# A change to a kernel

A Trainium2 kernel in raw Bass. Each change is traced through the code before it is run; then its result is given, and at the end why.

## The inputs

From the reference program:

~~~python
D_MODEL = 1024
BATCH = 1
SEQ = 512
DEPTH = 2
DEC_BATCH = 8
DEC_SEQ = 8
PAST_LEN = 1024
PAGE_SIZE = 128
N_A_LAYERS = DEPTH // 2
N_B_LAYERS = DEPTH - N_A_LAYERS
D_RNN = D_MODEL
N_LRU_BLOCKS = 8
LRU_BLOCK = D_RNN // N_LRU_BLOCKS
CONV_WIDTH = 4
LRU_C = 8.0
N_HEADS = 8
HEAD_DIM = D_MODEL // (2 * N_HEADS)
V_DIM = 2 * HEAD_DIM
D_FF = 2816
ROPE_THETA = 10000.0
Q_BLOCK = 128
NORM_EPS = 1e-6
N_ADA = 9
kernel_name = "yoco_hawk_diff_attn_macaron_adaln"
~~~

The reference program's inputs, by name, type and shape:

~~~text
x_prompt: float32 [1, 512, 1024]
x_sample: float32 [8, 8, 1024]
c_prompt: float32 [1, 1024]
c_sample: float32 [8, 1024]
state_conv: float32 [1, 8, 3, 1024]
state_h: float32 [1, 8, 1024]
cache_k: float32 [80, 128, 8, 2, 64]
cache_v: float32 [80, 128, 8, 128]
page_table: int32 [8, 8]
ada_w: float32 [2, 1024, 9216]
ada_b: float32 [2, 9216]
norm_g: float32 [2, 3, 1024]
ffn_w_gu: float32 [2, 2, 1024, 5632]
ffn_w_d: float32 [2, 2, 2816, 1024]
a_w_in: float32 [1, 1024, 2048]
a_conv_w: float32 [1, 4, 1024]
a_conv_b: float32 [1, 1024]
a_w_rg: float32 [1, 8, 128, 128]
a_b_rg: float32 [1, 1024]
a_w_ig: float32 [1, 8, 128, 128]
a_b_ig: float32 [1, 1024]
a_lambda: float32 [1, 1024]
a_w_out: float32 [1, 1024, 1024]
kv_ada_w: float32 [1024, 2048]
kv_ada_b: float32 [2048]
kv_norm_g: float32 [1024]
w_kv: float32 [1024, 2048]
b_w_q: float32 [1, 1024, 1024]
b_lambda: float32 [1, 4, 64]
b_subln_g: float32 [1, 128]
b_w_o: float32 [1, 1024, 1024]
final_g: float32 [1024]
~~~

## The kernel

This version passes the check below. Parts that the changes do not touch are left out, as marked.

~~~python
from contextlib import ExitStack
import math
import numpy as np
import concourse.bass as bass
from concourse import mybir
F32 = mybir.dt.float32
F32R = mybir.dt.float32r
I32 = mybir.dt.int32
ALU = mybir.AluOpType
ACT = mybir.ActivationFunctionType
AXX = mybir.AxisListType.X
P = 128
D_MODEL = 1024
SEQ = 512
DEC_BATCH = 8
DEC_SEQ = 8
PAST_LEN = 1024
PAGE = 128
# ... lines 19 to 27 left out
KT = D_MODEL // P
FT = D_FF // P
S_TOK = DEC_BATCH * DEC_SEQ
T = SEQ + S_TOK
TH = T // 2
PB = SEQ - TH
NC_ = 1 + DEC_BATCH
N_PAGES = PAST_LEN // PAGE
PADS = CONV_W - 1
SEG = PADS + DEC_SEQ
TPAD = PADS + SEQ + DEC_BATCH * SEG
TC = TPAD - PADS
TCH = TC // 2
S0 = SEQ + PADS
# ... lines 42 to 47 stand in the diff
N_MOD_TILES = 2 * ADA_TILES + 2 * KT
CONST = {}
_at = 0
for _name, _n in (("ident", P), ("ones", P), ("cond", KT * NC_), ("ada_b", N_MOD_TILES), ("norm_g", 6 * KT),
                  ("kv_g", KT), ("final_g", KT), ("conv_w", KT * CONV_W), ("conv_b", KT), ("b_rg", KT), ("b_ig", KT),
                  ("lru_lambda", KT), ("subln_g", 1), ("lam_p", 4 * HEAD_DIM), ("st_conv", KT * DEC_BATCH * PADS),
                  ("st_h", KT * DEC_BATCH), ("cos", T), ("sin", T), ("causal", P), ("smask", DEC_BATCH * S_TOK),
                  ("comb", S_TOK), ("map0", 1), ("map1", 1), ("fold", NC_)):
# ... lines 56 to 66 left out
CREDITS = {"k_out0": 16, "k_out1": 16, "v_out0": 16, "v_out1": 16, "w_done": 2, "w_lo": 2, "s0_free": 2,
           "s1_free": 2, "ada_done": 2, "ada_rows": 2, "ada_evac": 2,
           "norm_p": 2, "norm_s": 2, "norm_lo": 4, "res_tmp": 1, "h_lo": 2, "mod_ready": 1,
           "rg_conv": NCV, "rg_scan": 2 * NSC, "rg_gate": NGA, "gates_done": 2, "rope_done": 2, "v_turned": 1,
# ... lines 71 to 73 left out
def trunk(nc, consts, xT, page_table, ada_w, w_gu, w_d8, w_d6, w_in, w_gate, w_out, w_kv, w_q, w_o, k_cache, v_cache,
# ... lines 75 to 77 left out
    count = {"u": 0, "ada": ADA_FIRST, "norm": 0, "stat": 1, "h": 0, "res": 0, "rope": 0}
# ... lines 79 to 84 left out
    def down(**more):
        stage("down", 4, row=0, **more)
# ... lines 87 to 89 left out
    def ffn(layer, which):
# ... lines 91 to 95 left out
        for c, tiles in enumerate(CHUNKS):
            has_ada = not (layer == 1 and which == 1)
            stage("up", tiles, src=w_gu[2 * layer + which], row=first, has_ada=has_ada)
            count["h"] += tiles
            count["ada"] += tiles if has_ada else 0
# ... lines 101 to 107 left out
    stage("rglru", 8, src=w_in, row=0)
# ... lines 109 to 112 left out
    stage("kv", 8, src=w_kv, row=0)
    count["rope"] += 8
    ffn(1, 0)
    mixer_norm(L1_TILE0 + 24, CONST["norm_g"][0] + 8 * 4, True)
    stage("q", 4, src=w_q, row=0)
    count["rope"] += 8
# ... lines 119 to 123 left out
    assert count["ada"] * 2 == N_MOD_TILES
    with ExitStack() as ctx:
        def sb(name, shape, dt=F32, where=None):
            return (where or ctx).enter_context(nc.sbuf_tensor(name, shape, dt))
        cst = sb("cst", [P, N_CONST])
        x = sb("x", [P, KT, T])
        raw = [sb(f"raw{j}", [P, UNIT]) for j in range(2)]
# ... lines 131 to 138 stand in the diff
        hf = [sb(f"hf{j}", [P, T]) for j in range(2)]
        nt = [sb(f"nt{j}", [P, T]) for j in range(2)]
        mt = [*hf, *sg]
        rstd = sb("rstd", [P, T])
        small = sb("small", [P, 256])
        s_tmp = small[:, 0:S_TOK]
        r_tmp = small[:, S_TOK:2 * S_TOK]
# ... lines 146 to 169 left out
        pt_sb = sb("pt_sb", [1, DEC_BATCH * N_PAGES], I32)
        conv_sb = sb("conv_sb", [P, KT, NC_, PADS])
        h_sb = sb("h_sb", [P, KT, NC_])
        region = {}
        def laid(key, below, *tensors):
            with ExitStack() as part:
                if below:
                    sb("below_" + key, [P, below], F32, part)
                for name, shape, dt in tensors:
                    region[name] = sb(name, shape, dt, part)
# ... lines 180 to 189 stand in the diff
             ("gw0", [P, 256], F32), ("gw1", [P, 256], F32))
        laid("rope", 4 * hh + 2 * UNIT, ("swapped", [P, T], F32), ("rope_a", [P, T], F32),
             ("rope_b", [P, T], F32))
        laid("rope_out", 2 * hh, ("rk0", [P, T], F32), ("rk1", [P, T], F32), ("vraw", [P, T], F32),
             ("vt0", [P, SEQ], F32), ("vt1", [P, SEQ], F32), ("vts0", [S_TOK, P], F32), ("vts1", [S_TOK, P], F32))
        laid("attention", 0, ("kr0", [P, 4, N_HEADS, PAGE], F32), ("kr1", [P, 4, N_HEADS, PAGE], F32),
             *[(f"vr{i}", [P, N_HEADS * P], F32) for i in range(4)],
             ("qs", [P, N_HEADS, S_TOK], F32), ("ks", [P, N_HEADS, S_TOK], F32),
             ("vs", [S_TOK, N_HEADS, P], F32))
        att0 = 8192 + 4096 + 2 * N_HEADS * S_TOK + N_HEADS * P
        laid("att_prompt", att0, ("qh0", [P, SEQ], F32), ("qh1", [P, SEQ], F32), ("kh0", [P, SEQ], F32),
             ("kh1", [P, SEQ], F32), ("vh0", [P, 4, P], F32), ("vh1", [P, 4, P], F32), ("pp0", [P, 2, SEQ], F32),
             ("pp1", [P, 2, SEQ], F32), ("oT", [P, N_HEADS, T], F32), ("qbd", [P, N_HEADS * 144], F32),
             ("probs", [P, PAST_LEN + S_TOK], F32))
        laid("subln", 0, *[(f"sq{j}", [P, T], F32) for j in range(4)],
# ... lines 205 to 212 stand in the diff
        swapped, rope_a, rope_b = R["swapped"], R["rope_a"], R["rope_b"]
        rk, vraw, vt, vts = [R["rk0"], R["rk1"]], R["vraw"], [R["vt0"], R["vt1"]], [R["vts0"], R["vts1"]]
        kr, vr = [R["kr0"], R["kr1"]], [R[f"vr{i}"] for i in range(4)]
        oT, qs, ks, vs = R["oT"], R["qs"], R["ks"], R["vs"]
        qh, kh, vh = [R["qh0"], R["qh1"]], [R["kh0"], R["kh1"]], [R["vh0"], R["vh1"]]
        pp, att, attT = [R["pp0"], R["pp1"]], nt[0][:, 0:SEQ], nt[1][:, 0:SEQ]
        sq, rs = [R[f"sq{j}"] for j in range(4)], [R[f"rs{j}"] for j in range(N_HEADS)]
        qbd, probs, cmat, aT = R["qbd"], R["probs"], s_tmp, rstd
        new_sc, o_rows = hf[0][:, 0:S_TOK], [sg[0][0:S_TOK, 0:512], sg[1][0:S_TOK, 0:512]]
        ps = ctx.enter_context(nc.psum_tensor("ps", [P, 8, 512], F32))
# ... lines 223 to 227 left out
        def c(name, a=0, b=None):
            at, n = CONST[name]
            return cst[:, at + a:at + (n if b is None else b)]
        def by_seq(ap):
            return ap.rearrange("p (b s) -> p b s", b=DEC_BATCH)
        def seq_cols(tile, first, n, seg=SEG):
            base = tile[:, first:first + (DEC_BATCH - 1) * seg + n]
            return bass.AP(base.tensor, base.offset, [list(base.ap[0]), [seg, DEC_BATCH], [1, n]])
        ident, ones = c("ident"), c("ones")
        sems = {}
        def sem(name):
            if name not in sems:
# ... lines 240 to 248 stand in the diff
                     "coef_ready", "att_part", "s_small", "k_full0", "k_full1", *[f"v_full{i}" for i in range(4)],
                     "qbd_zero", "qbd_ready", "smasked", "smax", "snmx", "srs", "so_sq", "so_ln", "so_sum",
                     "so_rs", "so_n", "qs_in", "state_out",
                     "rg_pad", *CREDITS):
            sem(name)
        def count(name, n):
            return n + CREDITS.get(name, 0)
        def credit(eng, *names):
            for name in names:
                eng.sem_inc(sems[name], CREDITS[name])
        block = ctx.enter_context(nc.Block())
        @block.sync
# ... lines 261 to 296 stand in the diff
                if s["kind"] == "attention":
                    for j in range(2):
                        unit_load(w_o, j, u0 + j, j)
                    def head_load(h, j):
                        sp.wait_ge(sems["pv_done"], 4 * (h - 1) + CREDITS["pv_done"])
                        f = sems[f"ph_full{j}"]
                        sp.dma_start(qh[j][:, :], qT[h, :, 0:SEQ]).then_inc(f, 16)
                        sp.dma_start(kh[j][:, :], kT_out[h, :, 0:SEQ]).then_inc(f, 16)
                        sp.dma_start(vh[j][:, :, :], v_prompt[h]).then_inc(f, 16)
                    def page_of(b, p, cache):
                        return sp.value_load(pt_sb[0:1, bass.ds(b * N_PAGES + p, 1)], min_val=0,
                                             max_val=cache.shape[0] - 1)
                    def k_load(b, g):
                        pages = [page_of(b, 4 * g + p, k_cache) for p in range(4)]
                        sp.wait_ge(sems["kg_done"], 2 * (b - 1) + g + 1 + CREDITS["kg_done"])
                        for p in range(4):
                            sp.dma_start(kr[g][:, p, :, :], k_cache[bass.ds(pages[p], 1)].rearrange(
                                "o p (h n) -> p (o h) n", h=N_HEADS)).then_inc(sems[f"k_full{g}"], 16)
                    def v_load(b, g):
                        for p in range(4 * g, 4 * g + 4):
                            page = page_of(b, p, v_cache)
                            sp.wait_ge(sems["v_used"], N_PAGES * b + p - 3 + CREDITS["v_used"])
                            sp.dma_start(vr[p % 4][:, :], v_cache[bass.ds(page, 1)].rearrange(
# ... lines 320 to 326 left out
                    sp.wait_ge(sems["pt_in"], 16)
                    sp.wait_ge(sems["w_done"], u0 + CREDITS["w_done"])
                    k_load(0, 0)
                    for j in range(2):
                        sp.wait_ge(sems[f"k_out{j}"], 16 * 8 + CREDITS[f"k_out{j}"])
                        sp.wait_ge(sems[f"v_out{j}"], 16 * 8 + CREDITS[f"v_out{j}"])
                    sp.dma_start(qs[:, :, :], qT[:, :, SEQ:T].rearrange("h p s -> p h s")).then_inc(sems["qs_in"], 16)
                    sp.dma_start(ks[:, :, :], kT_out[:, :, SEQ:T].rearrange("h p s -> p h s"))\
                        .then_inc(sems["s_small"], 16)
                    sp.dma_start(vs[:, :, :], v_sample.rearrange("h s e -> s h e")).then_inc(sems["s_small"], 16)
# ... lines 337 to 348 left out
                if s["kind"] == "final":
                    n0 = 8 * s["norm"]
                    for i in range(0, 4):
                        for j in range(2):
                            sp.wait_ge(sems["norm_p"], n0 + 2 * i + j + 1 + CREDITS["norm_p"])
                            sp.dma_start(yT[2 * i + j], hf[j][:, :]).then_inc(sems[f"out_y{j}"], 16)
                    sp.wait_ge(sems["rg_conv"], NCV * KT + CREDITS["rg_conv"])
                    sp.wait_ge(sems["rg_scan"], NSC * KT + CREDITS["rg_scan"])
                    sp.dma_start(conv_out, conv_sb[:, :, :, :]).then_inc(sems["state_out"], 16)
                    sp.dma_start(h_out, h_sb[:, :, :]).then_inc(sems["state_out"], 16)
                    sp.wait_ge(sems["state_out"], 32)
                    for j in range(2):
                        sp.wait_ge(sems[f"out_y{j}"], 16 * 4 + CREDITS[f"out_y{j}"])
        @block.tensor
        def _(pe):
# ... lines 364 to 382 stand in the diff
                    if ready:
                        pe.wait_ge(sems[ready], first + k + 1 + CREDITS[ready])
                    whi = w_hi[j][:, k, P * half_tile:P * half_tile + P]
                    wlo = w_lo[j][:, k, P * half_tile:P * half_tile + P]
                    for n in range(2):
                        for r in (rhs_hi, rhs_lo):
                            pe.matmul(ps[:, 2 * s + n, 0:TH], whi, r[:, k, TH * n:TH * n + TH],
                                      start=(k == 0 and r is rhs_hi), stop=False)
                    for n in range(2):
                        mm = pe.matmul(ps[:, 2 * s + n, 0:TH], wlo, rhs_hi[:, k, TH * n:TH * n + TH],
                                       start=False, stop=(k == k_tiles - 1))
                mm.then_inc(sems[done], 1)
            def unit(u, j, rhs_hi, rhs_lo, k_tiles, ready, first, a=None, between=None):
                pe.wait_ge(sems["w_lo"], u + 1 + CREDITS["w_lo"])
                pe.wait_ge(sems["s0_free"], u + CREDITS["s0_free"])
                tile_products(j, 0, rhs_hi, rhs_lo, 0, k_tiles, ready if j == 0 else None, first, "out0_full")
# ... lines 399 to 403 left out
                tile_products(j, 1, rhs_hi, rhs_lo, 1, k_tiles, None, 0, "w_done")
                if a is not None:
                    ada_turn(a, j)
            def column_sums(st):
                pe.wait_ge(sems["sq_sum"], 9 * st + 9)
                for n in range(2):
# ... lines 410 to 416 stand in the diff
                    ada_turn(2 * i + j, j)
            for s in plan:
                u0, a0, n0 = s["u"], s["ada"], 8 * s["norm"]
                if s["kind"] == "norm" and s["norm"] == 0:
                    column_sums(0)
                if s["kind"] == "rglru":
                    def gates(n, j, i):
# ... lines 424 to 426 left out
                        for g in range(2):
                            for q in range(2):
                                mm = pe.matmul(ps[:, 4 + 2 * g + q, 0:TCH], gw[j][:, P * g:P * g + P],
                                               xc[j][:, TCH * q:TCH * q + TCH], start=True, stop=True)
                        mm.then_inc(sems["gates_done"], 1)
# ... lines 432 to 438 left out
                if s["kind"] in ("up", "kv", "q"):
                    for i in range(0, s["units"] // 2):
                        for j in range(2):
                            u = u0 + 2 * i + j
                            unit(u, j, hh_hi, hh_lo, KT, "norm_lo", n0 - 8,
                                 a0 + 2 * i + j if s["kind"] == "up" and s["has_ada"] else None)
# ... lines 445 to 459 left out
                if s["kind"] == "attention":
                    def scores(i, j, t):
                        n = P * (i + 1)
                        pe.wait_ge(sems["p_ready"], t + CREDITS["p_ready"])
                        for m in range(2):
                            rows = slice(64 * m, 64 * m + 64)
                            mm = pe.matmul(ps[:, 4 + m, 0:n], qh[j][rows, P * i:P * i + P], kh[j][rows, 0:n],
                                           start=True, stop=True)
                        mm.then_inc(sems["sc_full"], 1)
                    def turn(n, i, t, more):
# ... lines 470 to 473 left out
                        for b in range(i + 1):
                            mm = pe.transpose(ps[:, 6, P * b:P * b + P], att[:, P * b:P * b + P], ident)
                        mm.then_inc(sems["tp_done"], 1)
                    def weigh(h, i, j, t):
# ... lines 478 to 480 left out
                        for b in range(i + 1):
                            mm = pe.matmul(ps[:, 7, P * i:P * i + P], vh[j][:, b, :], attT[:, P * b:P * b + P],
                                           start=(b == 0), stop=(b == i))
                        mm.then_inc(sems["pv_done"], 1)
                    def page_scores(b, g):
# ... lines 486 to 488 left out
                        for h in range(N_HEADS):
                            mm = pe.matmul(ps[:, g, :].rearrange("p (n k) -> p n k", k=PAGE),
                                           qbd[:, P * h:P * h + P], kr[g][:, :, h, :],
                                           start=(h == 0), stop=(h == N_HEADS - 1))
                        mm.then_inc(sems["kg_done"], 1)
                    def new_scores(b, t):
                        pe.wait_ge(sems["attT_ready"], t + CREDITS["attT_ready"])
                        for h in range(N_HEADS):
                            mm = pe.matmul(ps[:, 6, 0:S_TOK], qbd[:, P * h:P * h + P], ks[:, h, :],
                                           start=(h == 0), stop=(h == N_HEADS - 1))
                        mm.then_inc(sems["ss_full"], 1)
# ... lines 500 to 507 left out
                    def page_outputs(b, g):
                        if g == 0:
                            pe.wait_ge(sems["at_ready"], b + 1 + CREDITS["at_ready"])
                        for p in range(4 * g, 4 * g + 4):
                            pe.wait_ge(sems[f"v_full{p % 4}"], 32 * b + 16 * g + 16)
                            for q in range(2):
                                mm = pe.matmul(ps[0:S_TOK, 2 + q, :], aT[:, S_TOK * p:S_TOK * p + S_TOK],
                                               vr[p % 4][:, 512 * q:512 * q + 512], start=(p == 0), stop=False)
                            mm.then_inc(sems["v_used"], 1)
                        if g == 1:
                            for q in range(2):
                                mm = pe.matmul(ps[0:S_TOK, 2 + q, :], aT[0:S_TOK, PAST_LEN // 2:PAST_LEN // 2 + S_TOK],
                                               vs[:, 4 * q:4 * q + 4, :].rearrange("s h e -> s (h e)"),
                                               start=False, stop=True)
                            mm.then_inc(sems["pvs_done"], 1)
                    def pick(b):
                        pe.wait_ge(sems["os_rows"], b + 1)
                        for h in range(N_HEADS):
                            mm = pe.matmul(ps[:, 3, 8 * h:8 * h + 8], o_rows[h // 4][:, P * (h % 4):P * (h % 4) + P],
                                           ident[0:S_TOK, 8 * h:8 * h + 8], start=True, stop=True)
                        mm.then_inc(sems["os_picked"], 1)
                    def round_(n, half, j, more):
                        pe.wait_ge(sems[f"ph_full{j}"], 48 * half + 48)
                        for i in range(4):
# ... lines 532 to 542 left out
                            turn(n, i, t, more)
# ... lines 544 to 555 left out
                    for h in range(N_HEADS):
# ... lines 557 to 559 left out
                        for n in range(2):
                            mm = pe.matmul(ps[:, 2 * (h % 4) + n, 0:TH], ones, sq[h % 4][:, TH * n:TH * n + TH],
                                           start=True, stop=True)
                        mm.then_inc(sems["so_sum"], 1)
        @block.scalar
        def _(act):
            credit(act, "ada_rows", "norm_p", "rg_gate", "p_ready", "attT_ready", "sp_ready", "at_ready")
            def split_unit(u, j):
                act.wait_ge(sems[f"raw_full{j}"], 16 * (u[0] + 1))
                act.wait_ge(sems["w_done"], u[1] - 1 + CREDITS["w_done"])
                act.activation(w_hi[j][:, :, :].rearrange("p k n -> p (k n)"), raw[j][:, :], ACT.Copy)\
                   .then_inc(sems["w_hi"], 1)
# ... lines 572 to 594 stand in the diff
                act.activation(sg[j][:, :], x[:, k, :], ACT.Square).then_inc(sems["sq_full"], 1)
            def statistics(st):
                act.wait_ge(sems["sums_full"], st + 1)
                act.activation(halves(rstd[:, :]), ps[:, 6:8, 0:TH], ACT.Ln, scale=1.0 / D_MODEL,
# ... lines 599 to 613 stand in the diff
                act.activation(sg[k][:, :], x[:, k, :], ACT.Square).then_inc(sems["sq_full"], 1)
            for i in range(1, KT // 2):
                for j in range(2):
                    square(0, 2 * i + j, j)
            split_unit((0, 0), 0)
            act.wait_ge(sems["setup_done"], 1)
            statistics(0)
            for s in plan:
                u0, h0 = s["u"], s["h"]
                n0 = 8 * s["norm"]
                if s["kind"] == "norm":
                    act.wait_ge(sems["mod_ready"], s["norm"] + 1 + CREDITS["mod_ready"])
                    for i in range(0, 2):
                        for j in range(4):
# ... lines 628 to 630 left out
                            act.activation(mt[j][:, 0:SEQ], nt[j % 2][:, 0:SEQ], ACT.Identity, scale=mod_a[:, k, 0:1],
                                           bias=mods[:, s["sh"] + k, 0:1]).then_inc(sems["norm_p"], 1)
                            act.wait_ge(sems["norm_p"], n0 + k + 1 + CREDITS["norm_p"])
                            act.wait_ge(sems["norm_s"], n0 + k + 1 + CREDITS["norm_s"])
                            act.activation(hh_hi[:, k, :], mt[j][:, :], ACT.Copy).then_inc(sems["norm_hi"], 1)
                if s["kind"] == "up":
                    if s["rope"] == 8 and s["row"] == 0:
                        for j in range(2):
                            act.wait_ge(sems[f"k_out{j}"], 16 * 4 + CREDITS[f"k_out{j}"])
                            act.wait_ge(sems[f"v_out{j}"], 32 * 4 + CREDITS[f"v_out{j}"])
# ... lines 641 to 648 stand in the diff
                            act.activation(halves(sg[j][:, :]), slot(0), ACT.Silu).then_inc(sems["s0_free"], 1)
                            if s["has_ada"]:
                                ada_rows(s["ada"] + 2 * i + j, j)
                            act.wait_ge(sems["s1_free"], u + 1 + CREDITS["s1_free"])
                            act.activation(h_hi[:, 2 * i + j, :], hf[j][:, :], ACT.Copy).then_inc(sems["h_hi"], 1)
                if s["kind"] == "down":
                    def squares(u, k):
# ... lines 656 to 672 left out
                if s["kind"] == "rglru":
                    def conv_in(n):
                        u = u0 + n
                        act.wait_ge(sems["out0_full"], u + 1)
                        act.wait_ge(sems["rg_conv"], NCV * (n - 1) + CV["tap3"] + CREDITS["rg_conv"])
                        act.activation(xp[:, PADS:PADS + TH], ps[:, 0, 0:TH], ACT.Copy)
                        act.activation(xp[:, PADS + TH:S0], ps[:, 1, 0:PB], ACT.Copy)
                        act.activation(seq_cols(xp, S0 + PADS, DEC_SEQ), by_seq(ps[:, 1, PB:TH]), ACT.Copy)\
                           .then_inc(sems["s0_free"], 1)
                    def square_y(n):
# ... lines 683 to 685 left out
                        act.activation(halves(gv[:, 0:T]), slot(1), ACT.Square).then_inc(sems["rg_gelu"], 1)
                    def gelu(n):
                        act.wait_ge(sems["rg_conv"], NCV * n + CV["gelu_arg"] + CREDITS["rg_conv"])
                        act.activation(gt[:, 0:T], gv[:, 0:T], ACT.Tanh, scale=math.sqrt(2.0 / math.pi))\
                           .then_inc(sems["rg_gelu"], 1)
# ... lines 691 to 708 left out
                    def product_hi(n, j):
                        act.wait_ge(sems["rg_scan"], NSC * n + SC["z_sample"] + CREDITS["rg_scan"])
                        act.activation(h_hi[:, n, :], hf[j][:, :], ACT.Copy).then_inc(sems["h_hi"], 1)
# ... lines 712 to 732 left out
                if s["kind"] in ("kv", "q"):
                    kv = s["kind"] == "kv"
                    for i in range(0, s["units"] // 2):
                        for j in range(2):
                            u = u0 + 2 * i + j
                            look_ahead(u0, i, j)
                            for t in range(1 if kv else 2):
                                r = s["rope"] + (2 * i + j if kv else 4 * i + 2 * j + t)
                                full = "w_done" if t else "out0_full"
                                act.wait_ge(sems[full], count(full, u + 1))
                                act.wait_ge(sems["rope_done"], r + CREDITS["rope_done"])
                                for q in range(4):
                                    cp = act.activation(halves(swapped[32 * q:32 * q + 32, :]),
                                                        ps[32 * (q ^ 1):32 * (q ^ 1) + 32, 2 * t:2 * t + 2, 0:TH],
                                                        ACT.Copy)
                                cp.then_inc(sems["rope_swap"], 1)
                            if kv:
                                act.wait_ge(sems["w_done"], u + 1 + CREDITS["w_done"])
                                act.wait_ge(sems["v_turned"], 2 * i + j + CREDITS["v_turned"])
                                act.activation(halves(vraw[:, :]), slot(1), ACT.Copy).then_inc(sems["s1_free"], 1)
                            for t in range(1 if kv else 2):
                                n, rj = (2 * i + j, j) if kv else (4 * i + 2 * j + t, t)
                                act.wait_ge(sems["rope_done"], s["rope"] + n + 1 + CREDITS["rope_done"])
# ... lines 756 to 762 left out
                if s["kind"] == "attention":
# ... lines 764 to 771 left out
                    def turned(i, t):
# ... lines 773 to 775 left out
                        act.activation(attT[:, 0:n], ps[:, 6, 0:n], ACT.Copy).then_inc(sems["attT_ready"], 1)
# ... lines 777 to 782 left out
                    def sample_turned(b):
                        act.wait_ge(sems["at_done"], b + 1 + CREDITS["at_done"])
                        act.wait_ge(sems["pvs_done"], b + CREDITS["pvs_done"])
                        act.activation(aT[:, 0:512], ps[:, 3, :], ACT.Copy)
                        act.activation(aT[0:S_TOK, 512:512 + S_TOK], ps[0:S_TOK, 2, 0:S_TOK], ACT.Copy)\
                           .then_inc(sems["at_ready"], 1)
                    def sample_rows(b):
                        act.wait_ge(sems["pvs_done"], b + 1 + CREDITS["pvs_done"])
                        act.wait_ge(sems["os_picked"], b + CREDITS["os_picked"])
                        act.activation(o_rows[0], ps[0:S_TOK, 2, :], ACT.Copy)
                        act.activation(o_rows[1], ps[0:S_TOK, 3, :], ACT.Copy).then_inc(sems["os_rows"], 1)
# ... lines 794 to 814 left out
                    def head_hi(h):
                        act.wait_ge(sems["so_n"], h + 1)
                        act.activation(h_hi[:, h, :], hf[h % 2][:, :], ACT.Copy).then_inc(sems["h_hi"], 1)
# ... lines 818 to 822 left out
                if s["kind"] == "final":
                    for i in range(0, 4):
                        for j in range(2):
                            k = 2 * i + j
                            act.wait_ge(sems["norm_t"], n0 + k + 1)
                            act.wait_ge(sems[f"out_y{j}"], 16 * i + CREDITS[f"out_y{j}"])
                            act.activation(hf[j][:, :], nt[j][:, :], ACT.Copy, scale=c("final_g")[:, bass.ds(k, 1)])\
                               .then_inc(sems["norm_p"], 1)
        @block.vector
        def _(dve):
# ... lines 833 to 841 stand in the diff
            lam_in = c("lru_lambda")
            dve.tensor_scalar(setup[2], lam_in, -1.0, None, ALU.mult).then_inc(sems["setup_step"], 1)
            dve.wait_ge(sems["setup_step"], 2)
            dve.tensor_tensor(setup[1], setup[2], lam_in, ALU.min).then_inc(sems["setup_step"], 1)
            dve.wait_ge(sems["setup_step"], 3)
            lp = c("lam_p").rearrange("p (a b d) -> p a b d", a=2, b=2)
# ... lines 848 to 853 left out
            dve.tensor_tensor(lam4[:, 0:1], lam4[:, 3:4], lam4[:, 2:3], ALU.subtract).then_inc(sems["setup_step"], 1)
# ... lines 855 to 904 left out
            dve.tensor_scalar(rg_brh, c("b_rg"), 0.5, None, ALU.mult).then_inc(sems["setup_step"], 1)
            dve.wait_ge(sems["setup_step"], 42)
            dve.tensor_scalar(rg_bih, c("b_ig"), 0.5, None, ALU.mult).then_inc(sems["setup_done"], 1)
            def split_unit(u, j):
                dve.wait_ge(sems["w_hi"], u + 1)
                dve.wait_ge(sems["w_done"], u - 1 + CREDITS["w_done"])
# ... lines 911 to 925 stand in the diff
                                  ps[:, 4 + j, 256:256 + 2 * NC_].rearrange("p (t n) -> p t n", t=2),
                                  c("ada_b")[:, bass.ds(2 * a, 2)].unsqueeze(2).to_broadcast([P, 2, NC_]),
                                  ALU.add).then_inc(sems["ada_evac"], 1)
            def clear_sums(n0):
                dve.wait_ge(sems["norm_t"], n0)
                dve.memset(rstd[:, :], 0.0).then_inc(sems["sq_sum"], 1)
            def add_square(st, k, j):
                dve.wait_ge(sems["sq_full"], 8 * st + k + 1)
# ... lines 934 to 948 stand in the diff
            split_unit(0, 0)
            def residual(u, k, t, res):
                dve.wait_ge(sems["w_done" if t else "out0_full"], count("w_done" if t else "out0_full", u + 1))
                dve.scalar_tensor_tensor(x[:, k, 0:TH], ps[:, 2 * t, 0:TH], mod_g[:, k, 0:1], x[:, k, 0:TH],
                                         ALU.mult, ALU.add)
                dve.scalar_tensor_tensor(x[:, k, TH:SEQ], ps[:, 2 * t + 1, 0:PB], mod_g[:, k, 0:1], x[:, k, TH:SEQ],
                                         ALU.mult, ALU.add)
                dve.wait_ge(sems["s0_free" if t else "s1_free"], count("s0_free" if t else "s1_free", u + t))
                dve.tensor_tensor(by_seq(r_tmp), by_seq(ps[:, 2 * t + 1, PB:TH]),
                                  mod_g[:, k, 1:NC_].unsqueeze(2).to_broadcast([P, DEC_BATCH, DEC_SEQ]),
# ... lines 959 to 962 left out
            def rope(u, t, r, scale, j):
                dve.wait_ge(sems["w_done" if t else "out0_full"], count("w_done" if t else "out0_full", u + 1))
# ... lines 965 to 970 left out
                dve.tensor_tensor(rk[j][:, :], rope_a[:, :], rope_b[:, :], ALU.add).then_inc(sems["rope_done"], 1)
            for s in plan:
                u0, h0 = s["u"], s["h"]
                n0 = 8 * s["norm"]
                if s["kind"] in ("norm", "final"):
                    if s["kind"] == "norm":
                        dve.wait_ge(sems["ada_evac"], s["ada"] + CREDITS["ada_evac"])
# ... lines 978 to 981 left out
                        gain = dve.scalar_tensor_tensor(
                            mod_a[:, :, :], sc, 1.0,
                            cst[:, s["g"]:s["g"] + 8].unsqueeze(2).to_broadcast([P, 8, NC_]), ALU.add, ALU.mult)
# ... lines 985 to 992 left out
                    def scaled(k, j):
# ... lines 994 to 996 left out
                        dve.tensor_tensor(nt[j % 2][:, :], x[:, k, :], rstd[:, :], ALU.mult)\
                           .then_inc(sems["norm_t"], 1)
                    def sample_gain(k, j):
                        dve.wait_ge(sems["norm_t"], n0 + k + 1)
                        dve.tensor_tensor(by_seq(m_tmp[j % 2]), by_seq(nt[j % 2][:, SEQ:T]),
                                          mod_a[:, k, 1:NC_].unsqueeze(2).to_broadcast([P, DEC_BATCH, DEC_SEQ]),
                                          ALU.mult).then_inc(sems["norm_tmp"], 1)
                    def sample_shift(k, j):
                        dve.wait_ge(sems["norm_tmp"], n0 + k + 1)
                        dve.wait_ge(sems["norm_lo"], n0 + k - 3 + CREDITS["norm_lo"])
                        dve.tensor_tensor(by_seq(mt[j][:, SEQ:T]), by_seq(m_tmp[j % 2]),
                                          mods[:, s["sh"] + k, 1:NC_].unsqueeze(2).to_broadcast(
                                              [P, DEC_BATCH, DEC_SEQ]),
                                          ALU.add).then_inc(sems["norm_s"], 1)
                    for i in range(0, 2):
                        for q in (0, 2):
                            for part in (scaled, sample_gain, sample_shift) if s["kind"] == "norm" else (scaled,):
                                for j in (q, q + 1):
                                    part(4 * i + j, j)
                if s["kind"] == "up":
# ... lines 1017 to 1024 stand in the diff
                            dve.wait_ge(sems["h_lo"], h - 1 + CREDITS["h_lo"])
                            dve.tensor_tensor(halves(hf[j][:, :]), halves(sg[j][:, :]), slot(1), ALU.mult)\
                               .then_inc(sems["s1_free"], 1)
                            if s["has_ada"]:
                                ada_bias(s["ada"] + 2 * i + j, j)
                if s["kind"] == "down":
# ... lines 1031 to 1048 left out
                if s["kind"] == "rglru":
# ... lines 1050 to 1052 left out
                    def conv(n, j):
# ... lines 1054 to 1060 left out
                        dve.tensor_copy(conv_sb[:, n, 1:NC_, :], seq_cols(xp, S0 + DEC_SEQ, PADS))\
# ... lines 1062 to 1074 left out
                    def gelu(n, j):
                        u, cv = u0 + n, NCV * n + CREDITS["rg_conv"]
                        dve.wait_ge(sems["rg_gelu"], NGE * n + GE["y2"])
# ... lines 1078 to 1082 left out
                        dve.wait_ge(sems["rg_gelu"], NGE * n + GE["gelu_tanh"])
# ... lines 1084 to 1086 left out
                    def back(n, j):
# ... lines 1088 to 1109 left out
                        dve.tensor_copy(h_sb[:, n, 1:NC_].unsqueeze(2), seq_cols(hs, S0 + DEC_SEQ - 1, 1))\
# ... lines 1111 to 1131 left out
                if s["kind"] in ("kv", "q"):
                    kv = s["kind"] == "kv"
                    for i in range(0, s["units"] // 2):
                        for j in range(2):
                            u = u0 + 2 * i + j
                            split_unit(u + 1, 1 - j)
                            for t in range(1 if kv else 2):
# ... lines 1139 to 1142 left out
                                rope(u, t, s["rope"] + n, 1.0 if kv else HEAD_DIM ** -0.5, rj)
# ... lines 1144 to 1240 left out
        def _(pool):
            credit(pool, "norm_lo", "h_lo")
            def lo_part(tile, k, hi, lo, hi_sem, n, lo_sem):
                pool.wait_ge(sems[hi_sem], count(hi_sem, n + 1))
                pool.tensor_tensor(lo[:, k, :], tile[:, :], hi[:, k, :].bitcast(F32), ALU.subtract)\
# ... lines 1246 to 1270 left out
def constants():
    out = {"ident": np.eye(P), "ones": np.ones((P, P)),
           "causal": np.where(np.arange(P)[None] <= np.arange(P)[:, None], 0, NEG)}
    half = HEAD_DIM // 2
    inv = (1.0 / (np.float32(ROPE_THETA) ** (np.arange(half, dtype=np.float32) * np.float32(2.0 / HEAD_DIM))))
    pos = np.concatenate([np.arange(SEQ), np.tile(PAST_LEN + np.arange(DEC_SEQ), DEC_BATCH)]).astype(np.float32)
    ang = (inv.astype(np.float32)[:, None] * pos[None]).astype(np.float32)
    out["cos"] = np.tile(np.cos(ang), (4, 1))
    out["sin"] = np.tile(np.concatenate([-np.sin(ang), np.sin(ang)]), (2, 1))
    row = np.arange(P)
    h, m, q = row // 16, row // 8 % 2, row % 8
    key = np.arange(S_TOK)
# ... lines 1283 to 1289 stand in the diff
    import concourse.bacc as bacc
    from concourse.bass_utils import run_bass_kernel_spmd
    a = {k: np.asarray(v) for k, v in inputs.items()}
    def rows(v):
        v = v.reshape(-1, KT, P)
        return v.transpose(2, 0, 1).reshape(P, -1)
    def units(w):
        k, n = w.shape
        return np.ascontiguousarray(w.reshape(k // P, P, n // 256, 256).transpose(2, 1, 0, 3)).reshape(n // 256, P, -1)
    def paired(wa, wb):
        k, n = wa.shape
        both = np.stack([w.reshape(k // P, P, n // P, P) for w in (wa, wb)], axis=3)
        return np.ascontiguousarray(both.transpose(2, 1, 0, 3, 4)).reshape(n // P, P, -1)
    k = constants()
    cond = np.concatenate([a["c_prompt"], a["c_sample"]])
    k["cond"] = cond.reshape(NC_, KT, P).transpose(2, 1, 0).reshape(P, -1)
    k["ada_b"] = rows(np.concatenate([a["ada_b"][0], a["kv_ada_b"], a["ada_b"][1]]))
# ... lines 1307 to 1311 left out
    k["lam_p"] = np.broadcast_to(a["b_lambda"].reshape(1, -1), (P, 4 * HEAD_DIM))
    k["st_conv"] = a["state_conv"][0].reshape(DEC_BATCH, PADS, KT, P).transpose(3, 2, 0, 1).reshape(P, -1)
    k["st_h"] = a["state_h"][0].reshape(DEC_BATCH, KT, P).transpose(2, 1, 0).reshape(P, -1)
    consts = np.concatenate([k[name].reshape(P, n) for name, (_, n) in CONST.items()], axis=1)
    tokens = np.concatenate([a["x_prompt"].reshape(SEQ, -1), a["x_sample"].reshape(S_TOK, -1)])
    gu, wd = a["ffn_w_gu"].reshape(4, D_MODEL, 2 * D_FF), a["ffn_w_d"].reshape(4, D_FF, D_MODEL)
    feeds = {
# ... lines 1319 to 1321 left out
        "ada_w": np.concatenate([units(a["ada_w"][0]), units(a["kv_ada_w"]), units(a["ada_w"][1])]),
        "w_gu": np.stack([paired(w[:, :D_FF], w[:, D_FF:]) for w in gu]),
        "w_d8": np.stack([np.stack([units(w[1024 * n:1024 * n + 1024]) for n in range(2)]) for w in wd]),
        "w_d6": np.stack([units(w[2048:]) for w in wd]),
        "w_in": paired(a["a_w_in"][0][:, :D_MODEL], a["a_w_in"][0][:, D_MODEL:]),
        "w_gate": np.concatenate([a["a_w_rg"][0], a["a_w_ig"][0]], axis=2),
# ... lines 1328 to 1334 left out
    outs = {"yT": (KT, P, T), "conv_out": (P, KT, NC_, PADS), "h_out": (P, KT, NC_), "kT_out": (N_HEADS, P, T),
# ... lines 1336 to 1338 left out
    for name, v in feeds.items():
        v = np.ascontiguousarray(v)
# ... lines 1341 to 1348 left out
    conv = o["conv_out"].transpose(2, 3, 1, 0).reshape(NC_, PADS, D_MODEL)
    h = o["h_out"].transpose(2, 1, 0).reshape(NC_, D_MODEL)
# ... lines 1351 to 1358 left out
    return tuple(np.ascontiguousarray(v) for v in got)
~~~

## The check

Each version is built for the chip and then run in the instruction-level simulator with its race detector on. The run must end, and the outputs must be finite and agree with the reference within bounds. A version can fail by a data race, a semaphore race, a deadlock, NaN or inf, wrong values, a read of memory that it has not written, or a refusal by the build. The simulator fills memory that was never written with NaN and refuses most reads of bytes that still belong to an earlier tile.

## Change 1, to the kernel above

~~~diff
--- before.py
+++ after.py
@@ -42,6 +42,7 @@
 UNIT = 8 * 256
 CHUNKS = (8, 8, 6)
 ADA_FIRST = 14
+ADA_RING = 4
 ADA_TILES = N_ADA * KT
 KV_TILE0 = ADA_TILES
 L1_TILE0 = ADA_TILES + 2 * KT
@@ -131,8 +132,7 @@
         w_hi = [sb(f"w_hi{j}", [P, 8, 256], F32R) for j in range(2)]
         w_lo = [sb(f"w_lo{j}", [P, 8, 256], F32R) for j in range(2)]
         mods = sb("mods", [P, N_MOD_TILES, NC_])
-        act_c = sb("act_c", [P, KT, NC_])
-        c_hl = sb("c_hl", [P, KT, 2 * NC_], F32R)
+        act_c = sb("act_c", [P, KT, 32])
         mod_a = sb("mod_a", [P, KT, NC_])
         mod_g = sb("mod_g", [P, KT, NC_])
         sg = [sb(f"sg{j}", [P, T]) for j in range(2)]
@@ -180,10 +180,7 @@
         hh = KT * T
         laid("linear", 0, ("hh_hi", [P, KT, T], F32R), ("hh_lo", [P, KT, T], F32R),
              ("h_hi", [P, KT, T], F32R), ("h_lo", [P, KT, T], F32R),
-             ("ada0", [P, KT, 256], F32), ("ada1", [P, KT, 256], F32),
-             ("ada_hi0", [P, KT, 256], F32R), ("ada_hi1", [P, KT, 256], F32R))
-        laid("ada_first", 2 * hh, *[(f"pro{j}", [P, KT, 256], F32) for j in range(4)])
-        laid("ada_lo", 4 * hh, ("ada_lo0", [P, KT, 256], F32R), ("ada_lo1", [P, KT, 256], F32R))
+             *[(f"ada{r}", [P, KT, 256], F32) for r in range(ADA_RING)])
         laid("rglru", 4 * hh, *[(n, [P, TPAD if n == "xp" else TC], F32) for n in
                                 ("xp", "xc0", "xc1", "th_r", "th_i", "tau", "a", "a2", "hs", "gv", "gt", "gy0",
                                  "gy1")],
@@ -205,8 +202,7 @@
              *[(f"rs{j}", [P, T], F32) for j in range(N_HEADS)])
         R = region
         hh_hi, hh_lo, h_hi, h_lo = R["hh_hi"], R["hh_lo"], R["h_hi"], R["h_lo"]
-        pro = [R[f"pro{j}"] for j in range(4)]
-        ada, ada_hi, ada_lo = ([R[f"{name}{j}"] for j in range(2)] for name in ("ada", "ada_hi", "ada_lo"))
+        ada = [R[f"ada{r}"] for r in range(ADA_RING)]
         xp, xc, th_r, th_i = R["xp"], [R["xc0"], R["xc1"]], R["th_r"], R["th_i"]
         tau, dec, dec2, hs, gv, gt, gy = R["tau"], R["a"], R["a2"], R["hs"], R["gv"], R["gt"], [R["gy0"], R["gy1"]]
         gw = [R["gw0"], R["gw1"]]
@@ -240,9 +236,8 @@
                 sems[name] = ctx.enter_context(nc.semaphore("s_" + name))
             return sems[name]
         for name in ("cst_in", "x_in", "pt_in", "cond_ready", "setup_done", "setup_exp", "setup_step", "raw_full0",
-                     "raw_full1", "w_hi", "out0_full", "ada_full0", "ada_full1", *[f"pro_full{j}" for j in range(4)],
-                     "c_split", "os_rows", "rg_gelu",
-                     "ada_hi", "ada_lo", "ada_turned", "sq_full", "sq_sum",
+                     "raw_full1", "w_hi", "out0_full", *[f"ada_full{r}" for r in range(ADA_RING)],
+                     "c_zero", "os_rows", "rg_gelu", "ada_turned", "sq_full", "sq_sum",
                      "sums_full", "rstd_ready", "ln_ready", "norm_t",
                      "norm_tmp", "norm_hi", "h_hi", "gw_full0", "gw_full1", "rope_swap", "rope_t2",
                      "ph_full0", "ph_full1", "sc_full", "masked", "max_ready",
@@ -261,36 +256,33 @@
         def _(sp):
             credit(sp, "k_out0", "k_out1", "v_out0", "v_out1", "out_y0", "out_y1")
             sp.dma_start(cst[:, :], consts).then_inc(sems["cst_in"], 16)
-            def ada_load(a, j):
-                sp.wait_ge(sems["ada_done"], a - 1 + CREDITS["ada_done"])
-                sp.dma_start(ada[j][:, :, :].rearrange("p k n -> p (k n)"), ada_w[a])\
-                   .then_inc(sems[f"ada_full{j}"], 16)
+            def ada_load(a):
+                r = a % ADA_RING
+                if a >= ADA_RING:
+                    sp.wait_ge(sems["ada_done"], a - ADA_RING + 1 + CREDITS["ada_done"])
+                sp.dma_start(ada[r][:, :, :].rearrange("p k n -> p (k n)"), ada_w[a])\
+                   .then_inc(sems[f"ada_full{r}"], 16)
             def unit_load(src, row, u, j):
                 sp.wait_ge(sems["w_lo"], u - 1 + CREDITS["w_lo"])
                 sp.dma_start(raw[j][:, 0:src.shape[-1]], src[row]).then_inc(sems[f"raw_full{j}"], 16)
-            def first_load(a, j):
-                sp.dma_start(pro[j][:, :, :].rearrange("p k n -> p (k n)"), ada_w[a]).then_inc(sems[f"pro_full{j}"], 16)
-            for j in range(4):
-                first_load(j, j)
+            for a in range(4):
+                ada_load(a)
             sp.dma_start(x[:, :, :], xT).then_inc(sems["x_in"], 16)
             sp.dma_start(pt_sb[:, :], page_table).then_inc(sems["pt_in"], 16)
-            for i in range(1, ADA_FIRST // 4):
-                for j in range(4):
-                    sp.wait_ge(sems["ada_lo"], 4 * i + j - 3)
-                    first_load(4 * i + j, j)
-            for a in range(ADA_FIRST // 4 * 4, ADA_FIRST):
-                sp.wait_ge(sems["ada_lo"], a - 3)
-                first_load(a, a % 4)
+            for a in range(4, ADA_FIRST):
+                ada_load(a)
             for s in plan:
                 u0, a0 = s["u"], s["ada"]
                 if s["kind"] == "up" and s["has_ada"] and s["row"] == 0 and u0 > 0:
                     sp.wait_ge(sems["rg_scan"], NSC * KT + CREDITS["rg_scan"])
+                    if s["rope"]:
+                        sp.wait_ge(sems["rope_done"], s["rope"] + CREDITS["rope_done"])
                 if s["units"]:
                     for i in range(s.get("loaded", 0) // 2, s["units"] // 2):
                         for j in range(2):
                             unit_load(s["src"], s["row"] + 2 * i + j, u0 + 2 * i + j, j)
                             if s["kind"] == "up" and s["has_ada"]:
-                                ada_load(a0 + 2 * i + j, j)
+                                ada_load(a0 + 2 * i + j)
                             if s["kind"] == "rglru":
                                 sp.wait_ge(sems["gates_done"], 2 * i + j - 1 + CREDITS["gates_done"])
                                 sp.dma_start(gw[j][:, :], w_gate[2 * i + j]).then_inc(sems[f"gw_full{j}"], 16)
@@ -364,19 +356,19 @@
             credit(pe, "os_picked", "w_done", "ada_done", "gates_done", "v_turned", "tp_done", "pv_done", "kg_done",
                    "v_used", "ss_full", "at_done", "pvs_done")
             def ada_products(a, j):
-                pe.wait_ge(sems["ada_lo"], a + 1)
+                r = a % ADA_RING
+                pe.wait_ge(sems[f"ada_full{r}"], 16 * (a // ADA_RING) + 16)
                 pe.wait_ge(sems["ada_evac"], a - 1 + CREDITS["ada_evac"])
                 for k in range(KT):
-                    pe.matmul(ps[0:2 * NC_, 4 + j, 0:256], c_hl[:, k, :], ada_hi[j][:, k, :],
-                              start=(k == 0), stop=False)
-                    mm = pe.matmul(ps[0:NC_, 4 + j, 0:256], c_hl[:, k, 0:NC_], ada_lo[j][:, k, :],
-                                   start=False, stop=(k == KT - 1))
+                    strip = slice(32 * (k % 4), 32 * (k % 4) + 32)
+                    mm = pe.matmul(ps[strip, 4 + j, 0:256], act_c[:, k, :], ada[r][:, k, :],
+                                   start=(k < 4), stop=(k >= KT - 4))
                 mm.then_inc(sems["ada_done"], 1)
             def ada_turn(a, j):
                 pe.wait_ge(sems["ada_rows"], a + 1 + CREDITS["ada_rows"])
                 for t in range(2):
                     mm = pe.matmul(ps[:, 4 + j, 256 + NC_ * t:256 + NC_ * t + NC_],
-                                   nt[j][0:2 * NC_, P * t:P * t + P], c("fold")[0:2 * NC_], start=True, stop=True)
+                                   nt[j][:, P * t:P * t + P], c("fold"), start=True, stop=True)
                 mm.then_inc(sems["ada_turned"], 1)
             def tile_products(j, half_tile, rhs_hi, rhs_lo, s, k_tiles, ready, first, done):
                 for k in range(k_tiles):
@@ -410,7 +402,7 @@
                     mm = pe.matmul(ps[:, 6 + n, 0:TH], ones, rstd[:, TH * n:TH * n + TH], start=True, stop=True)
                 mm.then_inc(sems["sums_full"], 1)
             pe.wait_ge(sems["cst_in"], 16)
-            pe.wait_ge(sems["c_split"], 2)
+            pe.wait_ge(sems["cond_ready"], 1)
             for i in range(0, ADA_FIRST // 2):
                 for j in range(2):
                     ada_products(2 * i + j, j)
@@ -572,23 +564,15 @@
             def look_ahead(u0, i, j):
                 split_unit((u0 // 2 + i + j, u0 + 2 * i + j + 1), 1 - j)
             act.wait_ge(sems["cst_in"], 16)
-            act.activation(act_c[:, :, :].rearrange("p k n -> p (k n)"), c("cond"), ACT.Silu)\
+            act.wait_ge(sems["c_zero"], 1)
+            act.activation(act_c[:, :, 0:NC_], c("cond").rearrange("p (k n) -> p k n", n=NC_), ACT.Silu)\
                .then_inc(sems["cond_ready"], 1)
-            act.wait_ge(sems["cond_ready"], 1)
-            act.activation(c_hl[:, :, 0:NC_], act_c[:, :, :], ACT.Copy).then_inc(sems["c_split"], 1)
             act.wait_ge(sems["setup_step"], 5)
             act.activation(setup[0], setup[1], ACT.Exp).then_inc(sems["setup_exp"], 1)
             act.activation(lam4[:, 2:4], lam4[:, 0:2], ACT.Exp).then_inc(sems["setup_exp"], 1)
-            def first_split(a, j, turn):
-                act.wait_ge(sems[f"pro_full{j}"], 16 * (turn + 1))
-                act.wait_ge(sems["ada_done"], a - 1 + CREDITS["ada_done"])
-                act.activation(ada_hi[j % 2][:, :, :], pro[j][:, :, :], ACT.Copy).then_inc(sems["ada_hi"], 1)
-            def ada_split(a, j, turn):
-                act.wait_ge(sems[f"ada_full{j}"], 16 * (turn + 1))
-                act.activation(ada_hi[j][:, :, :], ada[j][:, :, :], ACT.Copy).then_inc(sems["ada_hi"], 1)
             def ada_rows(a, j):
                 act.wait_ge(sems["ada_done"], a + 1 + CREDITS["ada_done"])
-                act.activation(nt[j][0:2 * NC_, 0:256], ps[0:2 * NC_, 4 + j, 0:256], ACT.Copy)\
+                act.activation(nt[j][:, 0:256], ps[:, 4 + j, 0:256], ACT.Copy)\
                    .then_inc(sems["ada_rows"], 1)
             def square(st, k, j):
                 act.wait_ge(sems["sq_sum"], 9 * st + k)
@@ -599,15 +583,8 @@
                                bias=eps_x).then_inc(sems["ln_ready"], 1)
                 act.wait_ge(sems["ln_ready"], st + 1)
                 act.activation(rstd[:, :], rstd[:, :], ACT.Exp, scale=-0.5).then_inc(sems["rstd_ready"], 1)
-            first_split(0, 0, 0)
-            for i in range(0, ADA_FIRST // 4):
-                for j in range(4):
-                    first_split(4 * i + j + 1, (j + 1) % 4, i + (j + 1) // 4)
-                    ada_rows(4 * i + j, j % 2)
-            for a in range(ADA_FIRST // 4 * 4, ADA_FIRST - 1):
-                first_split(a + 1, (a + 1) % 4, (a + 1) // 4)
+            for a in range(ADA_FIRST):
                 ada_rows(a, a % 2)
-            ada_rows(ADA_FIRST - 1, (ADA_FIRST - 1) % 2)
             act.wait_ge(sems["x_in"], 16)
             act.wait_ge(sems["sq_sum"], 1)
             for k in range(2):
@@ -641,8 +618,6 @@
                     for i in range(0, s["units"] // 2):
                         for j in range(2):
                             u, h = u0 + 2 * i + j, h0 + 2 * i + j
-                            if s["has_ada"]:
-                                ada_split(s["ada"] + 2 * i + j, j, (s["ada"] - ADA_FIRST) // 2 + i)
                             look_ahead(u0, i, j)
                             act.wait_ge(sems["out0_full"], u + 1)
                             act.wait_ge(sems["s1_free"], u - 1 + CREDITS["s1_free"])
@@ -833,9 +808,7 @@
             credit(dve, "w_lo", "s0_free", "s1_free", "ada_evac", "norm_s", "res_tmp", "mod_ready", "rg_conv",
                    "rg_scan", "rope_done",
                    "v_ready", "att_ready", "o_evac", "nmx_ready", "c_ready", "os_evac")
-            dve.wait_ge(sems["c_split"], 1)
-            dve.tensor_tensor(c_hl[:, :, NC_:2 * NC_], act_c[:, :, :], c_hl[:, :, 0:NC_].bitcast(F32), ALU.subtract)\
-               .then_inc(sems["c_split"], 1)
+            dve.memset(act_c[:, :, :], 0.0).then_inc(sems["c_zero"], 1)
             dve.memset(eps_x, EPS).then_inc(sems["setup_step"], 1)
             dve.wait_ge(sems["setup_step"], 1)
             dve.wait_ge(sems["cst_in"], 16)
@@ -911,15 +884,6 @@
                 dve.tensor_tensor(w_lo[j][:, :, :].rearrange("p k n -> p (k n)"), raw[j][:, :],
                                   w_hi[j][:, :, :].rearrange("p k n -> p (k n)").bitcast(F32),
                                   ALU.subtract).then_inc(sems["w_lo"], 1)
-            def first_split(a, j):
-                dve.wait_ge(sems["ada_hi"], a + 1)
-                dve.wait_ge(sems["ada_done"], a - 1 + CREDITS["ada_done"])
-                dve.tensor_tensor(ada_lo[j % 2][:, :, :], pro[j][:, :, :], ada_hi[j % 2][:, :, :].bitcast(F32),
-                                  ALU.subtract).then_inc(sems["ada_lo"], 1)
-            def ada_split(a, j):
-                dve.wait_ge(sems["ada_hi"], a + 1)
-                dve.tensor_tensor(ada_lo[j][:, :, :], ada[j][:, :, :], ada_hi[j][:, :, :].bitcast(F32),
-                                  ALU.subtract).then_inc(sems["ada_lo"], 1)
             def ada_bias(a, j):
                 dve.wait_ge(sems["ada_turned"], a + 1)
                 dve.tensor_tensor(mods[:, bass.ds(2 * a, 2), :],
@@ -934,15 +898,8 @@
                 dve.wait_ge(sems["sq_sum"], 9 * st + k + 1)
                 dve.tensor_tensor(rstd[:, :], rstd[:, :], sg[j][:, :], ALU.add).then_inc(sems["sq_sum"], 1)
             dve.memset(rstd[:, :], 0.0).then_inc(sems["sq_sum"], 1)
-            first_split(0, 0)
-            for i in range(0, ADA_FIRST // 4):
-                for j in range(4):
-                    first_split(4 * i + j + 1, (j + 1) % 4)
-                    ada_bias(4 * i + j, j % 2)
-            for a in range(ADA_FIRST // 4 * 4, ADA_FIRST - 1):
-                first_split(a + 1, (a + 1) % 4)
+            for a in range(ADA_FIRST):
                 ada_bias(a, a % 2)
-            ada_bias(ADA_FIRST - 1, (ADA_FIRST - 1) % 2)
             for i in range(0, KT // 2):
                 for j in range(2):
                     add_square(0, 2 * i + j, j)
@@ -1017,8 +974,6 @@
                     for i in range(0, s["units"] // 2):
                         for j in range(2):
                             u, h = u0 + 2 * i + j, h0 + 2 * i + j
-                            if s["has_ada"]:
-                                ada_split(s["ada"] + 2 * i + j, j)
                             split_unit(u + 1, 1 - j)
                             dve.wait_ge(sems["w_done"], u + 1 + CREDITS["w_done"])
                             dve.wait_ge(sems["s0_free"], u + 1 + CREDITS["s0_free"])
@@ -1283,7 +1238,7 @@
     seen = (key[None, None] // 8 == np.arange(DEC_BATCH)[None, :, None]) & (key[None, None] % 8 <= q[:, None, None])
     out["smask"] = np.where(seen, 0, NEG).reshape(P, -1)
     out["comb"] = key[None] == (8 * h + q)[:, None]
-    out["fold"] = (np.arange(NC_)[None] == row[:, None] % NC_) & (row < 2 * NC_)[:, None]
+    out["fold"] = np.arange(NC_)[None] == row[:, None] % 32
     out["map0"], out["map1"] = (m == 0)[:, None], (m == 1)[:, None]
     return {k: v.astype(np.float32) for k, v in out.items()}
 def kernel(**inputs):
~~~

### Trace

Step 1. Hunks in order.
- `ADA_RING = 4` is new.
- `act_c` grows to [P, KT, 32] and `c_hl` goes.
- `linear` now holds ada0..3, and `pro`, `ada_hi` and `ada_lo` go.
- Semaphores become `ada_full0..3` and `c_zero`. `pro_full*`, `c_split`, `ada_hi` and `ada_lo` go.
- SP: `ada_load(a)` uses slot a % 4, and a `rope_done` wait is added before some up stages.
- PE: `ada_products` writes four 32-partition strips of bank 4+j in F32. `ada_turn` contracts 128 rows, and the start wait is `cond_ready`.
- ACT: Silu writes `act_c[:, :, 0:NC_]` after `c_zero`. The splits go, and `ada_rows` moves 128 partitions.
- DVE: a memset of `act_c` replaces the low split, and the other splits go.
- Host: `fold` becomes col == row % 32.

Step 2. Is `act_c` whole before PE reads it? DVE runs `dve.memset(act_c[:, :, :], 0.0).then_inc(sems["c_zero"], 1)`. ACT waits `cst_in` 16 and `c_zero` 1, writes columns 0..8 and increments `cond_ready`. PE waits `cond_ready` 1. Columns 9..31 hold zero, and the memset reaches PE through ACT's wait. The Silu output is [P,8,9] and its input `cond`, 72 columns, is rearranged to [P,8,9]. The shapes match.

Step 3. Ring counts. Loads 0..3 have no wait. Load 4 waits real `ada_done` 1, so tile 0 is done. Load 13 waits 10, so tile 9 is done, and 13 and 9 share slot 1. Load 79 waits 76, tile 75 done, both slot 3. PE waits `16 * (a // ADA_RING) + 16`: a=0 gives 16, a=14 gives 64 on slot 2 (loads 2, 6, 10, 14), and a=79 gives 320 after 20 loads. A second load on a slot semaphore is issued only after PE consumed the first, so two in-flight DMAs never share one count. The CREDITS term for `ada_done` matches PE's credit.

Step 4. Can this deadlock? In the prologue PE product a needs slot a and `ada_evac` a-1, meaning tile a-2 evacuated. ACT `ada_rows(a)` needs product a, the turn needs the rows, and DVE `ada_bias(a)` needs the turn. SP's load 4 needs product 0 only. In up stages each unit loads one tile and uses one tile, and the wait is looser than the old a-1. The chain always moves.

Step 5. PSUM. For k=0..3 the strips are 0, 32, 64 and 96 with start true, and k=4..7 accumulate into them with stop. Four groups are open in one bank. The Trainium skill (PSUM) says that first_mm clears the bank only on the written quadrants, and that groups in different quadrants are independent. The k=1 start therefore leaves strip 0's bits, and k=4 adds. The turn's start clears bits on all quadrants of the bank but not data, and it runs after `ada_rows`. The next product on that bank restarts each strip. Output starts at 0/32/64/96 with K=128, which the skill's TensorE page allows as column tiles. All four are full row-tile matmuls, so no two row tiles meet in a bank.

Step 6. Bank collisions. Product a waits until DVE read tile a-2 from the same bank. ACT reads bank 4+j after `ada_done` a+1. PE next touches that bank in the turn, after `ada_rows` a+1. Unit matmuls use banks 0..3. The wider quadrants add readers and writers only under these same waits. Gates use banks 4..7; their readers precede the next up stage through scan, output products, residual and norm.

Step 7. Values. PSUM rows 32s+n hold the partial over k%4 = s for condition n, and rows with n≥9 are zero products. `fold` is 1 at row % 32 == col, so the turn sums four partials into [128, 9]. All 128 rows of `nt[j]` columns 0:256 are written by `ada_rows` first. F32 operands need no hi/lo split, and both are legal in SBUF.

Step 8. `nt` hazards. `ada_rows(a)` overwrites what `ada_turn(a-2)` read. It waits for product a, and PE completes matmuls in order, so the old turn is done. Norm reads of `nt` columns 0:SEQ are by ACT and lead to `norm_hi` and `norm_lo`, which precede the product.

Step 9. Overlays. The ring covers 4hh..4hh+8192. rglru ends at 603+12*600+512 = 8315, so ada2 and ada3 now meet `a`..`gw1` by DMA. SP waits `rg_scan` NSC*KT before the up stage at row 0, u0>0. Gate reads precede the scans that consume them, and DVE is FIFO, so the full count covers these.

In the other direction, gw0's load for the first rglru unit u0 follows `w_lo` u0-1. The split of u0-2 needs `w_done` u0-3, that is down unit u0-4 finished. The last up unit is u0-5, so its PE reads are complete. The writer of `rg_pad` is in lines left out; the readers of that area are still PE ada matmuls.

Step 10. Rope overlays 4hh+4096..5824, inside ada2. Does a DMA for ffn(1,0) overwrite it while kv still ropes? a=58 is the first there and takes slot 2, exactly this area. The added wait is `rope_done` 8 plus credit, met by the last `rk` add, which follows all reads of `swapped`, `rope_a` and `rope_b`. All kv unit loads precede that wait on SP. For ffn(0,1) `s["rope"]` is 0. In q no further ada load follows; the first swap waits `out0_full`, behind every ada matmul on PE.

Step 11. Attention reuses the ring for `qbd` and `probs`. Tile 79 was loaded and consumed in ffn(1,0), which is before q, and PE order covers it. The clearing of `qbd` is in lines left out.

Step 12. Space in floats: consts 2996, x 4608, raw 4096, w_hi and w_lo 8192, mods 1440, act_c 256, mod_a and mod_g 144, sg/hf/nt 3456, rstd 576, small 256, pt 64, conv 216, h 72. That is 26372. The region peak is 18432+8315 = 26747. The sum is 53119, or 212476 bytes, against about 212,800. The change adds 184-144 = 40 floats, 160 bytes. Lines 146 to 169 are left out and may allocate more, so the total cannot be closed; about 300 bytes remain on the printed lines, about 500 before.

Step 13. Removed waits. The ACT and DVE splits only guarded the split buffers. Consumers of `ada_hi`, `ada_lo`, `c_split` and `pro_full` are removed in all printed lines.

Step 14. Weighing. No fault is found. The riskiest new access is the DMA of tile 58 into slot 2 over the rope scratch, closed by `sp.wait_ge(sems["rope_done"], s["rope"] + CREDITS["rope_done"])`. The remaining doubt is the thin space margin. The forecast is that the version passes.

Verdict before the run: it passes the check (chance of passing: 77 in 100).

### Result

The version deadlocked.

~~~text
DeadlockException: Deadlock detected!
simulate(): machine quiescent with 17 timeline(s) still parked — deadlock:
  core 0 I-12228: parked on SemWait { wait: SyncWait { sync_type: semaphore, id: 167, ant_name: Some("s_s1_free"), wait_mode: sem_ge_imm, wait_value: Some(90), wait_reg: None }, receive_overhead_ns: 12 }
  core 0 I-22393: parked on SemWait { wait: SyncWait { sync_type: semaphore, id: 107, ant_name: Some("s_raw_full0"), wait_mode: sem_ge_imm, wait_value: Some(720), wait_reg: None }, receive_overhead_ns: 4 }
  core 0 I-25438: parked on SemWait { wait: SyncWait { sync_type: semaphore, id: 109, ant_name: Some("s_w_hi"), wait_mode: sem_ge_imm, wait_value: Some(89), wait_reg: None }, receive_overhead_ns: 11 }
  core 0 I-27632: parked on SemWait { wait: SyncWait { sync_type: semaphore, id: 126, ant_name: Some("s_norm_hi"), wait_mode: sem_ge_imm, wait_value: Some(33), wait_reg: None }, receive_overhead_ns: 35 }
[cut]
~~~

## Trying a fix

Step 10 places the added `rope_done` wait but takes all kv unit loads to suffice. Recounted, the units before `ffn(1, 0)` are 34, 12, 34 and 8, so its first unit is 88. On its last unit, 87, the kv stage looks one ahead. ACT's `look_ahead` needs load 88 (`s_raw_full0` 720 = 16 * 45), and DVE's `split_unit` needs that split (`s_w_hi` 89). Both stand before the swap and the `rope` of unit 87. SP waits for `rope_done` 8 plus credit before it issues load 88, so the three wait in a ring. `s_s1_free` 90 is likely PE waiting for unit 87's `vraw` copy, and `s_norm_hi` 33 is the next norm's first tile. The message is cut before SP. Only the ring load touches the rope scratch, so the wait belongs between `unit_load` and `ada_load`. Waiting for fewer ropes would leave the overwrite open.

~~~diff
--- before.py
+++ after.py
@@ -276,6 +276,4 @@
                 if s["kind"] == "up" and s["has_ada"] and s["row"] == 0 and u0 > 0:
                     sp.wait_ge(sems["rg_scan"], NSC * KT + CREDITS["rg_scan"])
-                    if s["rope"]:
-                        sp.wait_ge(sems["rope_done"], s["rope"] + CREDITS["rope_done"])
                 if s["units"]:
                     for i in range(s.get("loaded", 0) // 2, s["units"] // 2):
@@ -283,4 +281,6 @@
                             unit_load(s["src"], s["row"] + 2 * i + j, u0 + 2 * i + j, j)
                             if s["kind"] == "up" and s["has_ada"]:
+                                if s["rope"]:
+                                    sp.wait_ge(sems["rope_done"], s["rope"] + CREDITS["rope_done"])
                                 ada_load(a0 + 2 * i + j)
                             if s["kind"] == "rglru":
~~~

Load 88 writes only `raw0` and keeps its `w_lo` wait, so the look-ahead can finish and unit 87 can rope. Tile 58 still waits for `rope_done` 8 plus credit before it enters slot 2, and later ring loads find the wait already met. No buffer or count changes. The risks are a left-out line that makes unit 87's rope need load 89, and a fault in the stages after unit 87 that the deadlock hid. Passing is likely. Chance of passing: 83 in 100.

The patched version passed the check.

The run confirms that the ring of waits is gone and that tile 58 still enters slot 2 without a race; the patched version was not run on a chip. The patch cures the fault. The repeated waits after the first are already met. SP issues in order, so load 89 also stands behind the `rope_done` wait, which gives up that prefetch beside the last rope. Issuing it ahead of the first `ada_load` is untested. Unit 87's `s1_free` line was guessed.

## Why change 1 failed

A wait may stand on an issuing queue only if nothing that must satisfy it needs an instruction queued behind it. The rule comes from the code's own waits. Before the change `ada0` and `ada1` ended at `4 * hh + 2 * UNIT`, where the rope scratch begins, so no ring DMA reached it. ACT wrote `ada_hi0` there, after its own `k_out` and `v_out` waits, and SP's unit loads stood behind no rope wait. A chip would hang too (not run): the Trainium skill's page Debugging Trainium Hangs names unsatisfiable semaphore waits as a cause.

The trace in hindsight. Step 10 went wrong. It said "All kv unit loads precede that wait on SP" and took this as enough. The loads of 80 to 87 do precede it, but kv's consumers run one unit ahead. Both calls, and ACT's place before the swap, are printed.

Step 4 checked progress only for ada tiles and concluded "The chain always moves", without putting the new SP wait into the chain. Step 14 then named the deadlocking line as the line that closes the risk. The guard itself was right: the patched version keeps the same wait and count, one place later on SP.

Step 11 is incomplete: by the printed shapes `pp1` and `oT` also overlay the ring, besides `qbd` and `probs`. No fault follows from that, and the patched version passes.

To carry over. When a wait is added to an issuing queue, list what is queued behind it and check whether the work that must satisfy the wait first needs any of it, especially where split or prefetch code runs one unit ahead.
